# A change to a kernel

A Trainium2 kernel in raw Bass. Each change is traced through the code before it is run; then its result is given, and at the end why.

## The inputs

From the reference program:

~~~python
D_MODEL = 1024
BATCH = 1
SEQ = 256
DEPTH = 2
MOBA_HEADS = 8
HEAD_DIM = 64
MOBA_BLOCK = 256
MOBA_TOPK = 3
MOBA_Q_CHUNK = 16
MLA_HEADS = 8
MLA_Q_LORA = 384
MLA_KV_LORA = 256
MLA_NOPE = 64
MLA_ROPE = 32
MLA_V = 64
ROPE_THETA = 10000.0
DIFF_HEADS = 4
DIFF_QK = 64
DIFF_V = 2 * DIFF_QK
PLE_DIM = 256
Q_BLOCK = 128
NORM_EPS = 1e-5
NEG = -1e30
MOBA_W = MOBA_HEADS * HEAD_DIM
MLA_W = MLA_HEADS * MLA_V
DIFF_W = DIFF_HEADS * DIFF_V
DIFF_QK_W = DIFF_HEADS * 2 * DIFF_QK
IN_SIZES = (MOBA_W, MOBA_W, MOBA_W, MOBA_W,
            MLA_Q_LORA, MLA_KV_LORA, MLA_ROPE, MLA_W,
            DIFF_QK_W, DIFF_QK_W, DIFF_W, DIFF_W)
IN_WIDTH = sum(IN_SIZES)
N_BRANCH = 3
ALPHA = (2 * DEPTH) ** 0.25
BETA = (8 * DEPTH) ** -0.25
D_MIX = D_MODEL
GROUP_DIM = 64
W_A = D_MIX // 4
W_SSD = D_MIX // 2
W_CONF = D_MIX - W_A - W_SSD
A_CONV = 3
SSD_HEAD_DIM = 64
SSD_HEADS = W_SSD // SSD_HEAD_DIM
SSD_GROUPS = 2
SSD_STATE = 128
SSD_CONV = 4
SSD_CHUNK = 128
CONF_KERNEL = 31
def setup_inputs(seed=0):
    out = dict(first_inputs(seed))
    for name, value in second_inputs(seed + 1).items():
        if name != "x":
            out[name + "_2"] = value
    return out
def setup_inputs(seed=0):
    import zlib
    import numpy as np
    out = dict(_drawn_inputs(seed))
    spreads = {}
    factors = {'mla_q_norm_g': 8.0,
     'mla_kv_norm_g': 8.0,
     'diff_lambda': 2.862,
     'diff_subln_g': 8.0,
     'b_merge': 8.0,
     'conf_ln_g_2': 4.339,
     'conf_ln_b_2': 5.741,
     'norm_final_2': 8.107,
     'conv_ssd_b_2': 3.349,
     'ssd_norm_w_2': 3.432,
     'norm_ffn_2': 2.703}
    for name, (base, spread) in spreads.items():
        noise = np.random.default_rng([zlib.crc32(name.encode()), seed]).standard_normal(out[name].shape)
        drawn = base * np.exp(spread * noise) if base else spread * noise
        out[name] = __import__('jax').numpy.asarray(drawn.astype(out[name].dtype))
    for name, factor in factors.items():
        out[name] = (out[name] * factor).astype(out[name].dtype)
    return out
~~~

## The kernel

This version passes the check below. Parts that the changes do not touch are left out, as marked.

~~~python
from contextlib import ExitStack
import numpy as np
import concourse.bass as bass
from concourse import mybir
F32 = mybir.dt.float32
ACT = mybir.ActivationFunctionType
ALU = mybir.AluOpType
AX = mybir.AxisListType
P = 128
S = 256
TT = S // P
D = 1024
DT = D // P
LAYERS = 2
# ... lines 15 to 40 left out
Q_NM, Q_CA, Q_CS, Q_CSB, Q_DS, Q_NW, Q_CC, Q_CCB, Q_CG, Q_CB, Q_NF, Q_NL, Q_BC, P2_END = (
# ... lines 42 to 79 left out
    def at(self, turn, n):
        return turn * self.per + n
# ... lines 82 to 98 left out
    def wait_drained(self, eng, turn, name):
        g = self.index(name)
        s = self.drained[self.owner[g]]
        eng.wait_ge(s.h, s.at(turn, self.nth(g)))
# ... lines 103 to 105 left out
            self.wait_drained(eng, turn, self.names[g - BANKS])
        return g % BANKS
BATCHES = [("moba", 0), ("moba", 1), ("diff", 0), ("diff", 1), ("mla", 0), ("mla", 1)]
ORDER1 = [
# ... lines 110 to 116 stand in the diff
    ("az0", "v"), ("az1", "v"), ("V", 3), ("A", 4), ("bz0", "v"), ("bz1", "v"), ("B", 4),
    ("cz0", "v"), ("cz1", "v"), ("V", 4), ("A", 5), ("dn0", "v"), ("dn1", "v"),
    ("mg0", "a"), ("mg1", "a"), ("B", 5), ("mg2", "a"), ("mg3", "a"), ("V", 5),
] + [(f"ba{j}", "v") for j in range(4)] + [
# ... lines 121 to 124 left out
STEPS = ("A", "B", "V")
UNITS1 = (
# ... lines 127 to 132 left out
    + [x for n, w in enumerate(("w_a", "w_b", "w_c"))
# ... lines 134 to 138 left out
SPLIT1 = ([f"{h}{x}{n}" for h in "ad" for x in "qkv" for n in range(2)] + ["mc0", "mc1"]
          + [f"{z}z{n}" for z in "abc" for n in range(2)] + [f"mg{j}" for j in range(12)])
SPLIT2 = ["gg", "gv", "ac", "ax", "xb0", "xb1", "xb2", "xb3", "ab", "z0", "z1"]
KINDS1 = ["split" if name in ("w_in", "w_merge") and cols == 256 else "plain" for name, _, cols, _ in UNITS1]
assert KINDS1.count("split") == len(SPLIT1) and len(SPLIT1) % 2 == 0
# ... lines 144 to 152 stand in the diff
    return unit.rearrange("p (k t n) -> p t k n", t=2, n=P)[:, t]
def quarter(unit, k):
    return unit[:, k * 512:(k + 2) * 512]
def build_kernel(nc, a, out):
    ctx = ExitStack()
    with ctx:
# ... lines 159 to 164 left out
        def signal(name, per=0):
            return Signal(sem(name), per)
# ... lines 167 to 174 left out
        xT = sb("xT", [P, DT, S])
        m0 = ExitStack()
        xh = sb_r("x_high", [P, DT, S], m0)
        m0.close()
        sq = sb("sq", [P, DT, S])
# ... lines 180 to 202 left out
        peT = sb("peT", [P, 2, S], m1)
# ... lines 204 to 212 left out
        pleT, merged = aqk, dqk
# ... lines 214 to 217 left out
        cat = sb("cat", [P, DT, S], m2)
        rs2 = sb("rs2", [P, 4, S], m2)
        q2 = sb("q2", [P, P2_END], m2)
# ... lines 221 to 233 left out
        gc = sb("gc", [P, 2, S], m3)
        ap_ = sb("ap_", [P, 2, A_TAPS - 1 + S], m3)
        acs_b = sb("ac_sb", [P, 2, S], m3)
        ac_y = sb("ac_y", [P, 2, S], m3)
# ... lines 238 to 240 left out
        dtt = sb("dtt", [P, 8, TT * 8], m3)
        dtb = sb("dtb", [P, TT, 8, P], m3)
        acs = sb("acs", [P, TT, 8], m3)
# ... lines 244 to 247 left out
        yt = sb("yt", [P, 2, S], m3)
# ... lines 249 to 305 left out
        vlink = signal("vector_step", 34)
# ... lines 307 to 312 left out
        def views(b, n=2):
            return bank[b][:, :].rearrange("p (t s) -> p t s", t=n)
# ... lines 315 to 356 left out
        full2 = signal("group2_full", len(ORDER2))
        over_ready = signal("over_list_ready")
        @block.sync
        def _(sp):
# ... lines 361 to 373 left out
            for u, unit in enumerate(units2):
                s, n = slot_freed(kinds2, u) if u >= RING else (w_free, u + 1)
                sp.wait_ge(s.h, s.at(LAYERS, n))
# ... lines 377 to 424 left out
        d2v = signal("drained2_by_vector", sum(o == "v" for _, o in ORDER2))
        G2 = Groups(ORDER2, full2, d2a, d2v)
# ... lines 427 to 429 left out
        z_t = signal("gate_z_tanh", 2)
        dte, dtl, dta = signal("dt_exp", 1), signal("dt_ln", 1), signal("dt_done", 1)
        dtb_r = signal("dt_spread", 1)
# ... lines 433 to 440 stand in the diff
        ff_full, ff_t, ff_g, ff_h, ff_down = (signal(n) for n in (
            "ffn_full", "ffn_tanh", "ffn_gate_done", "ffn_h_ready", "ffn_down_done"))
        g_full, u_full, mo_t, mo_g, mo_h, hT_full, hT_ready = (signal(n, HS) for n in (
# ... lines 444 to 454 left out
        nrm = {n: signal("final_" + n) for n in ("sq", "full", "eps", "std", "rstd", "h")}
        fin_full = signal("result_full")
        @block.tensor
        def _(pe):
            owed = [None]
            def mm(dst, w, x, start, stop, share=False):
                ins = pe.matmul(dst, w, x, start=start, stop=stop, skip_group_check=share)
                if owed[0]:
                    ins.then_inc(owed[0].h, 1)
                    owed[0] = None
                return ins
# ... lines 466 to 497 left out
            def layer_body(layer):
# ... lines 499 to 505 left out
                def take(cols, k):
                    u = turn_to("plain")
                    s = landed[u % RING]
                    pe.wait_ge(s.h, s.at(layer, 16 * (u // RING + 1)))
                    return unit_view(u % RING, cols, k)
# ... lines 511 to 516 left out
                def begin(name):
                    return G1.wait_bank(pe, layer, name)
                def project(name, w, x, k, m=P, wait_x=None):
                    b = begin(name)
                    for t in range(2):
                        for kk in range(k):
                            if wait_x and t == 0 and kk % 2 == 0:
                                wait_x(kk // 2)
                            ins = mm(views(b)[0:m, t, :], w[:, kk, t * m:(t + 1) * m], x[:, kk, :],
                                     kk == 0, kk == k - 1)
                    ins.then_inc(full.h, 1)
# ... lines 528 to 591 left out
                for name, who in ORDER1:
# ... lines 593 to 609 left out
                    elif name == "ms":
                        G1.wait_drained(pe, layer, "mc2")
# ... lines 612 to 628 left out
                    elif name[:2] == "pl":
                        j = int(name[2])
                        if j == 0:
                            w = take(1024, 2)
                            G1.wait_drained(pe, layer, "pt")
# ... lines 634 to 638 left out
                    elif name[:1] == "r":
                        if name == "rk":
                            G1.wait_drained(pe, layer, "mc2")
# ... lines 642 to 681 left out
                    elif name[:2] == "ou":
                        project(name, take(256, 8), merged, 8, wait_x=None if name != "ou0" else (
                            lambda j: pe.wait_ge(mgd.h, mgd.at(layer, 5 + j))))
                    elif name[:2] == "pg":
                        project(name, take(256, 8), r1, 8, wait_x=None if name != "pg0" else (
# ... lines 687 to 696 left out
                    else:
                        split_project(begin(name), *take_split(name), wait_x if name == "aq0" else None)
# ... lines 699 to 712 left out
            def take(cols, k):
                u = turn_to("plain")
                unit_wait(pe, first_units + u)
                return unit_view(u % RING, cols, k)
# ... lines 717 to 723 left out
            def mixer(m):
                def begin(name):
                    return G2.wait_bank(pe, m, name)
                def project(name, w, x, k=DT):
                    b = begin(name)
                    for t in range(2):
                        for kk in range(k):
# ... lines 731 to 736 stand in the diff
                        if wait_x and kk % 2 == 0:
                            wait_x(kk // 2)
                        ins = mm(views(b)[:, t, :], ONES[width], src[:, kk, :], n == 0, n == len(tiles) - 1)
                    return ins
                for name, _ in ORDER2:
                    if name == "ms":
                        begin(name)
                        mean(name, sq, range(DT), wait_x=lambda j: pe.wait_ge(
                            sq_ready.h, sq_ready.at(m, j + 1))).then_inc(full2.h, 1)
                    elif name == "dt":
                        w = take(8, 8)
                        b = begin(name)
                        for t in range(TT):
                            for kk in range(DT):
                                ins = mm(bank[b][:, 8 * t:8 * t + 8], h[:, kk, t * P:(t + 1) * P],
                                         w[:, kk, :], kk == 0, kk == DT - 1)
                        ins.then_inc(full2.h, 1)
                    elif name == "acs":
                        pe.wait_ge(dta.h, dta.at(m, 1))
                        b = begin(name)
# ... lines 757 to 759 left out
                        mm(bank[b][:, 8:16], cst[:, C_TRI:C_TRI + P], x[:, 1, :], False, True).then_inc(
                            full2.h, 1)
                    elif name[:3] == "acb":
# ... lines 763 to 770 left out
                        ins.then_inc(full2.h, 1)
                    elif name[:2] == "xt":
# ... lines 773 to 778 left out
                        ins.then_inc(full2.h, 1)
                    elif name[:2] == "cb":
# ... lines 781 to 783 left out
                        b = begin(name)
                        mm(bank[b][:, 0:S], xc[:, 4 + g, 0:P], xc[:, 6 + g, :], True, True)
                        mm(bank[b][:, S:S + P], xc[:, 4 + g, P:S], xc[:, 6 + g, P:S], True, True).then_inc(full2.h, 1)
                    elif name in ("cm", "cv"):
                        s = cf_sum if name == "cm" else cf_sq
                        pe.wait_ge(s.h, s.at(m, 1))
                        begin(name)
                        mean(name, gc if name == "cm" else sq, (0, 1) if name == "cm" else (4, 5), 0, KV_LORA).then_inc(full2.h, 1)
                    elif name[:2] == "ys":
                        j = int(name[2])
                        if j == 0:
                            G2.wait_drained(pe, m, "xt1")
                        pe.wait_ge(em_r.h, em_r.at(m, 2 * j + 2))
                        b = begin(name)
# ... lines 798 to 801 left out
                        ins.then_inc(full2.h, 1)
                    elif name == "gn":
                        pe.wait_ge(yz_sq.h, yz_sq.at(m, 1))
                        begin(name)
                        mean(name, sq, (0, 1), 0, KV_LORA)
                        mean(name, sq, (2, 3), 1, KV_LORA).then_inc(full2.h, 1)
# ... lines 808 to 816 stand in the diff
                if n < 3:
                    G2.wait_drained(pe, n - 1, [f"wo{j}" for j in range(4) if G2.index(f"wo{j}") % BANKS == 0][0])
                for kk in range(DT):
                    if kk % 2 == 0:
                        pe.wait_ge(nrm["sq"].h, 4 * (n - 1) + kk // 2 + 1)
                    ins = mm(views(0)[:, 0, :], ONES[D], sq[:, kk, :], kk == 0, kk == DT - 1)
# ... lines 823 to 825 left out
            def down(w, x):
                for kk in range(2):
                    for t in range(DT):
# ... lines 829 to 855 left out
            down(take(1024, 2), hf[:, 0]).then_inc(ff_down.h, 1)
# ... lines 857 to 977 left out
        def _(act):
            def fn(dst, src, func, **kw):
                return nc.scalar.activation(dst, src, func, **kw)
# ... lines 981 to 1002 left out
            def layer_body(layer):
                def drain(name, dst, scale=1.0, rows=slice(0, P)):
                    b = G1.wait_full(act, layer, name)
                    copy(dst, views(b)[rows], scale).then_inc(dr_a.h, 1)
# ... lines 1007 to 1026 left out
                def after(name):
                    split1(layer, SPLIT1.index(name) + 2)
                def gate_tanh(names, first):
                    for i, name in enumerate(names):
# ... lines 1031 to 1033 left out
                        fn(tmp[:, i, :], bank[b][:, :], ACT.Tanh, scale=0.5).then_inc(z_tanh.h, 1)
# ... lines 1035 to 1046 left out
                drain("aq0", aqk[:, 0:2, :], scale)
                after("aq0")
                drain("aq1", aqk[:, 2:4, :], scale)
# ... lines 1050 to 1052 left out
                drain("av0", av[:, :, 0:S])
                after("av0")
                drain("av1", av[:, :, S:512])
                after("av1")
                act.wait_ge(lamp.h, lamp.at(layer, 1))
                fn(lam[:, 0:2], lam[:, 0:2], ACT.Exp).then_inc(lame.h, 1)
                exps(0)
                drain("dq0", dqk[:, 0:2, :], scale)
                after("dq0")
                drain("dq1", dqk[:, 2:4, :], scale)
                after("dq1")
                take_turned(0)
                after("dk0")
                after("dk1")
                take_y(0)
                exps(1)
                drain("dv0", dv[:, :, 0:S])
                after("dv0")
                drain("dv1", dv[:, :, S:512])
                after("dv1")
                take_turned(1)
                for i, name in enumerate(("mc0", "mc1")):
                    b = G1.wait_full(act, layer, name)
                    copy(cq[:, 2 * i:2 * i + 2, :], views(b))
                    fn(gates[:, 2 * i:2 * i + 2, :], views(b), ACT.Square).then_inc(dr_a.h, 1)
                take_y(1)
                exps(2)
                b = G1.wait_full(act, layer, "mc2")
# ... lines 1081 to 1091 stand in the diff
                for j in range(4):
# ... lines 1093 to 1100 stand in the diff
                take_turned(3)
                gate_tanh(("az0", "az1"), 0)
                take_y(3)
                act.wait_ge(y_ready.h, y_ready.at(layer, 4))
                fn(gates[:, 0:4, :], y[:, 8:12, :], ACT.Square).then_inc(dn_sq.h, 1)
# ... lines 1106 to 1112 left out
                fn(rstd[:, :, :], rstd[:, :, :], ACT.Sqrt).then_inc(dn_std.h, 1)
# ... lines 1114 to 1120 left out
                after("mg3")
                for j in range(4, 12):
                    merge_gate(j)
                for j in range(4):
                    drain(f"ou{j}", ou[:, 2 * j:2 * j + 2, :], 0.5)
                for j in range(4):
# ... lines 1127 to 1129 left out
                    fn(tmp[:, j % 2, :], bank[b][:, :], ACT.Tanh, scale=0.5).then_inc(dr_a.h, 1)
                    if j >= 2:
                        after(f"mg{8 + j}")
                for j in range(4):
# ... lines 1134 to 1137 left out
                    fn(sq[:, 2 * j:2 * j + 2, :], r1[:, 2 * j:2 * j + 2, :], ACT.Square).then_inc(ln_sq.h, 1)
                G1.wait_drained(act, layer, "lv")
                fn(rstd[:, 0, :], rstd[:, 0, :], ACT.Sqrt).then_inc(ln_std.h, 1)
                for t in range(DT):
                    act.wait_ge(normed.h, normed.at(layer, t + 1))
                    fn(xT[:, t, :], r1[:, t, :], ACT.Identity, bias=par[:, P_LB + t:P_LB + t + 1]).then_inc(
# ... lines 1144 to 1151 left out
            def after(m, name):
                i = m * (len(SPLIT2) + 2 * FD) + SPLIT2.index(name)
                def free(t):
                    if t == 0:
                        act.wait_ge(used.h, first_splits + i + 1)
                    else:
                        G2.wait_full(act, m, name)
                if i + 2 < len(split_at2):
                    split2(i + 2, free)
# ... lines 1161 to 1164 left out
            def mixer(m):
# ... lines 1166 to 1171 left out
                G2.wait_drained(act, m, "ms")
                fn(rs2[:, 0, :], rs2[:, 0, :], ACT.Sqrt).then_inc(std_ready.h, 1)
                high_parts(2 * m)
                b = G2.wait_full(act, m, "gg")
                fn(ta[:, 0], views(b), ACT.Tanh, scale=0.5).then_inc(d2a.h, 1)
                after(m, "gg")
                after(m, "gv")
                b = G2.wait_full(act, m, "ac")
                copy(acs_b[:, :, :], views(b)).then_inc(d2a.h, 1)
                after(m, "ac")
                after(m, "ax")
                act.wait_ge(pad0, 3)
                for j in range(4):
                    b = G2.wait_full(act, m, f"xb{j}")
                    copy(xp[:, 2 * j:2 * j + 2, SSD_TAPS - 1:], views(b)).then_inc(d2a.h, 1)
                    after(m, f"xb{j}")
                after(m, "ab")
                for j in range(4):
                    act.wait_ge(xc_half.h, xc_half.at(m, j + 1))
                    fn(xth[:, 2 * j:2 * j + 2, :], xc[:, 2 * j:2 * j + 2, :], ACT.Tanh).then_inc(xc_t.h, 1)
                act.wait_ge(dt_neg.h, dt_neg.at(m, 1))
                act.wait_ge(par2_in.h, par2_in.at(m, par2_in.per))
                fn(bc[:, 8:16], bc[:, 8:16], ACT.Exp)
# ... lines 1195 to 1221 stand in the diff
            def norm(n):
                for j in range(4):
                    if n < 3:
                        G2.wait_drained(act, n - 1, f"wo{j}")
                    square(j).then_inc(nrm["sq"].h, 1)
                act.wait_ge(nrm["eps"].h, n)
                fn(rs2[:, 0, :], rs2[:, 0, :], ACT.Sqrt).then_inc(nrm["std"].h, 1)
# ... lines 1229 to 1238 left out
            with act.Fori(0, FD // 2) as jj:
                for half in range(2):
                    act.wait_ge(ff_full.h, jj * 4 + (2 * half + 1))
                    fn(ta[:, half], views(2 * half), ACT.Tanh, scale=0.5).then_inc(ff_t.h, 1)
# ... lines 1243 to 1245 left out
            fn(ta[:, 0], views(0), ACT.Tanh, scale=0.5).then_inc(ff_t.h, 1)
# ... lines 1247 to 1251 left out
            fn(lg[:, :, 6, 0:1], lg[:, :, 5, 0:1], ACT.Exp).then_inc(rt_exp.h, 1)
# ... lines 1253 to 1258 left out
            def tanh(turn, s):
                act.wait_ge(g_full.h, turn * HS + s + 1)
                fn(ta[:, 0], views(0), ACT.Tanh, scale=0.5).then_inc(mo_t.h, 1)
# ... lines 1262 to 1316 left out
        def _(dve):
            link_at = [0, 0]
            def tt_(dst, x, z, op):
                return nc.vector.tensor_tensor(dst, x, z, op)
            def ts(dst, x, s1, s2=None, op0=ALU.mult, op1=None):
                if op1 is None:
                    return nc.vector.tensor_scalar(dst, x, s1, None, op0)
                return nc.vector.tensor_scalar(dst, x, s1, s2, op0, op1)
            def stt(dst, x, s1, z, op0, op1):
                return nc.vector.scalar_tensor_tensor(out=dst, in0=x, scalar=s1, in1=z, op0=op0, op1=op1)
            turn = [0]
            def link(ins):
                link_at[0] += 1
                ins.then_inc(vlink.h, 1)
                dve.wait_ge(vlink.h, vlink.at(turn[0], link_at[0]))
            def layer_body(layer):
                turn[0] = layer
                def drain(name, dst):
                    b = G1.wait_full(dve, layer, name)
                    nc.vector.tensor_copy(dst, views(b)).then_inc(dr_v.h, 1)
# ... lines 1337 to 1372 left out
                def x_low(i):
                    dve.wait_ge(xh_ready.h, xh_ready.at(layer, i + 1))
                    pair = slice(2 * i, 2 * i + 2)
                    tt_(xl[:, pair, :], xT[:, pair, :], xh[:, pair, :].bitcast(F32), ALU.subtract).then_inc(
# ... lines 1377 to 1384 left out
                drain("ak0", aqk[:, 4:6, :])
                drain("ak1", aqk[:, 6:8, :])
                dve.wait_ge(par_in.h, par_in.at(layer, par_in.per))
                ts(par2[:, 0:24], par[:, P_BM:P_BM + 24], 0.5).then_inc(halfb.h, 1)
# ... lines 1389 to 1396 left out
                drain("dk0", dqk[:, 4:6, :])
                drain("dk1", dqk[:, 6:8, :])
                softmax(1)
                softmax(2)
                b = G1.wait_full(dve, layer, "ms")
                ts(rstd[:, 0:2, :], views(b), 1e-6, None, ALU.add).then_inc(dr_v.h, 1)
# ... lines 1403 to 1438 left out
                for j in range(2):
                    b = G1.wait_full(dve, layer, f"dn{j}")
                    ts(rstd[:, 2 * j:2 * j + 2, :], views(b), 1e-5, None, ALU.add).then_inc(dr_v.h, 1)
# ... lines 1442 to 1448 left out
                for c, br in enumerate("abc"):
                    for j in range(4):
# ... lines 1451 to 1454 left out
                        if c == 0:
                            stt(dst, g, 1.0, views(b), ALU.add, ALU.mult).then_inc(dr_v.h, 1)
                            continue
                        u = tmp[:, j % 2, :].rearrange("p (t s) -> p t s", t=2)
                        stt(u, g, 1.0, views(b), ALU.add, ALU.mult).then_inc(dr_v.h, 1)
# ... lines 1460 to 1467 left out
                for j in range(4):
# ... lines 1469 to 1471 left out
                    stt(merged[:, 2 * j:2 * j + 2, :], u, 0.5, r1[:, 2 * j:2 * j + 2, :], ALU.mult, ALU.add).then_inc(
                        r2_ready.h, 1)
                b = G1.wait_full(dve, layer, "lm")
                for j in range(4):
                    pair = slice(2 * j, 2 * j + 2)
                    tt_(r1[:, pair, :], merged[:, pair, :], views(b)[:, 0:1, :].broadcast_to([P, 2, S]),
                        ALU.subtract).then_inc((centred if j < 3 else dr_v).h, 1)
                b = G1.wait_full(dve, layer, "lv")
                ts(rstd[:, 0, :], views(b)[:, 0, :], 1e-5, None, ALU.add).then_inc(dr_v.h, 1)
# ... lines 1481 to 1490 left out
            def low_part(k, n):
                dve.wait_ge(hh_ready.h, hh_ready.at(k, n + 1))
                pair = slice(2 * n, 2 * n + 2)
                tt_(hl[:, pair, :], h[:, pair, :], hh[:, pair, :].bitcast(F32), ALU.subtract).then_inc(
                    hl_ready.h, 1)
            def mixer(m):
                def drain(name):
                    return G2.wait_full(dve, m, name)
# ... lines 1499 to 1502 left out
                b = drain("ms")
                ts(rs2[:, 0, :], views(b)[:, 0, :], 1e-5, None, ALU.add).then_inc(d2v.h, 1)
# ... lines 1505 to 1515 left out
                b = drain("gv")
                G2.wait_drained(dve, m, "gg")
                stt(gp[:, :, CONF_TAPS - 1:], ta[:, 0], 1.0, views(b), ALU.add, ALU.mult).then_inc(d2v.h, 1)
                G2.wait_drained(dve, m, "gv")
                def conv(dsts, srcs, cols, bias, k0, k1):
                    for k in range(k0, k1):
                        for dst, src, c, bb in zip(dsts, srcs, cols, bias):
                            x = src[:, k:k + S]
                            if k == 0 and bb is not None:
                                ins = ts(dst, x, q2[:, c:c + 1], q2[:, bb:bb + 1], ALU.mult, ALU.add)
                            elif k == 0:
                                ins = ts(dst, x, q2[:, c:c + 1])
                            else:
                                ins = stt(dst, x, q2[:, c + k:c + k + 1], dst, ALU.mult, ALU.add)
# ... lines 1530 to 1532 left out
                def conf(k0, k1):
                    return conv([gc[:, t, :] for t in range(2)], [gp[:, t, :] for t in range(2)],
                                [Q_CC + CONF_TAPS * t for t in range(2)], [Q_CCB, Q_CCB + 1], k0, k1)
                link(conf(0, 16))
                b = drain("ax")
                G2.wait_drained(dve, m, "ac")
                tt_(ap_[:, :, A_TAPS - 1:], acs_b[:, :, :], views(b), ALU.mult).then_inc(d2v.h, 1)
                G2.wait_drained(dve, m, "ax")
# ... lines 1541 to 1546 stand in the diff
                    conv([xc[:, t, :] for t in (2 * j, 2 * j + 1)], [xp[:, t, :] for t in (2 * j, 2 * j + 1)],
                         [Q_CS + SSD_TAPS * t for t in (2 * j, 2 * j + 1)],
                         [Q_CSB + t for t in (2 * j, 2 * j + 1)], 0, SSD_TAPS).then_inc(xc_half.h, 1)
                    if j:
                        silu_x(m, j - 1)
                b = drain("dt")
                v2 = dtt[:, 0, :].rearrange("p (t e) -> p t e", t=TT)
                tt_(v2, bank[b][:, 0:16].rearrange("p (t e) -> p t e", t=TT),
# ... lines 1555 to 1560 stand in the diff
                dve.wait_ge(dt_w.h, dt_w.at(m, 1))
                link(ts(dtt[:, 5, :], dtt[:, 3, :], 1.0, None, ALU.is_equal))
                dve.wait_ge(dtl.h, dtl.at(m, 1))
                tt_(dtt[:, 4, :], dtt[:, 4, :], dtt[:, 5, :], ALU.add)
                link(stt(dtt[:, 3, :], dtt[:, 3, :], -1.0, dtt[:, 5, :], ALU.add, ALU.add))
                link(nc.vector.reciprocal(dtt[:, 3, :], dtt[:, 3, :]))
                link(tt_(dtt[:, 4, :], dtt[:, 4, :], dtt[:, 3, :], ALU.mult))
                link(tt_(dtt[:, 4, :], dtt[:, 4, :], dtt[:, 2, :], ALU.mult))
                link(stt(dtt[:, 6, :], dtt[:, 0, :], 0.0, dtt[:, 4, :], ALU.max, ALU.add))
                stt(dtt[:, 7, :].rearrange("p (t e) -> p t e", t=TT),
                    dtt[:, 6, :].rearrange("p (t e) -> p t e", t=TT), -1.0,
                    bc[:, 8:16].unsqueeze(1).broadcast_to([P, TT, 8]), ALU.mult, ALU.mult).then_inc(dta.h, 1)
# ... lines 1573 to 1588 stand in the diff
                    mask = cst[:, C_MASKT:C_MASKT + S]
                    for t in range(2):
                        e = 2 * j + t
                        stt(em[:, e, 0:S], views(b)[:, t, :], acs[:, 0, e:e + 1], mask, ALU.subtract, ALU.add)
                        ins = stt(em[:, e, S:384], views(b)[:, t, P:S], acs[:, 1, e:e + 1], mask[:, 0:P],
                                  ALU.subtract, ALU.add)
                    ins.then_inc(d2v.h, 1)
                for t in range(TT):
                    b = drain(f"xt{t}")
# ... lines 1598 to 1612 stand in the diff
                        k = 2 * j + t
                        ins = stt(cat[:, 2 + k, :], xc[:, k, :], q2[:, Q_DS + k:Q_DS + k + 1], views(b)[:, t, :],
                                  ALU.mult, ALU.add)
# ... lines 1616 to 1639 stand in the diff
                G2.wait_drained(dve, m, "wo3")
            def silu_x(m, j):
                dve.wait_ge(xc_t.h, xc_t.at(m, j + 1))
                stt(xc[:, 2 * j:2 * j + 2, :], xth[:, 2 * j:2 * j + 2, :], 1.0, xc[:, 2 * j:2 * j + 2, :],
                    ALU.add, ALU.mult).then_inc(xc_done.h, 1)
            def norm(n, dst, w):
                dve.wait_ge(nrm["full"].h, n)
                ts(rs2[:, 0, :], views(0)[:, 0, :], 1e-5, None, ALU.add).then_inc(nrm["eps"].h, 1)
                dve.wait_ge(nrm["std"].h, n)
                link(nc.vector.reciprocal(rs2[:, 0, :], rs2[:, 0, :]))
                for t in range(DT):
                    ins = stt(dst[:, t, :], xT[:, t, :], q2[:, w + t:w + t + 1], rs2[:, 0, :], ALU.mult, ALU.mult)
# ... lines 1652 to 1664 left out
            with dve.Fori(0, FD // 2) as jj:
                for half in range(2):
                    dve.wait_ge(ff_t.h, jj * 2 + (half + 1))
                    stt(tb[:, half], ta[:, half], 1.0, views(2 * half), ALU.add, ALU.mult).then_inc(ff_g.h, 1)
                    dve.wait_ge(ff_g.h, jj * 2 + (half + 1))
                    dve.wait_ge(ff_full.h, jj * 4 + (2 * half + 2))
                    stt(hf[:, half], tb[:, half], 0.5, views(2 * half + 1), ALU.mult, ALU.mult).then_inc(ff_h.h, 1)
            dve.wait_ge(ff_t.h, FD)
            stt(tb[:, 0], ta[:, 0], 1.0, views(0), ALU.add, ALU.mult).then_inc(ff_g.h, 1)
            dve.wait_ge(ff_g.h, FD)
            dve.wait_ge(ff_full.h, 2 * FD)
            stt(hf[:, 0], tb[:, 0], 0.5, views(1), ALU.mult, ALU.mult).then_inc(ff_h.h, 1)
# ... lines 1677 to 1695 left out
            tt_(lg[:, :, 5, 0:1], lg[:, :, 4, 1:2], lg[:, :, 4, 0:1], ALU.subtract).then_inc(rt_top.h, 1)
# ... lines 1697 to 1726 left out
            ts(over_n[:, :], over[:, 2, 0:4], float(EXPERTS - 1), None, ALU.min).then_inc(over_ready.h, 1)
# ... lines 1728 to 1730 left out
            def silu_gate(turn, s):
                dve.wait_ge(mo_t.h, turn * HS + s + 1)
                stt(tb[:, 0], ta[:, 0], 1.0, views(0), ALU.add, ALU.mult).then_inc(mo_g.h, 1)
# ... lines 1734 to 1737 left out
            def low(turn, q, s=0):
                u = [n for n, kind in enumerate(KINDS_E) if kind == "split"][q]
                for k in (0, 2):
                    dve.wait_ge(eh_done.h, turn * 56 + s * 8 + (2 * q + k // 2 + 1))
                    tt_(quarter(ewl[:, q % 2], k), quarter(ring_e[:, slot_e(u)], k),
                        quarter(ewh[:, q % 2], k).bitcast(F32), ALU.subtract).then_inc(ev_done.h, 1)
            def gathered_low(turn, half):
                dve.wait_ge(xg_ready.h, xg_ready.at(turn, half + 1))
                part = slice(4 * half, 4 * half + 4)
                tt_(xgl[:, part, :], views(5 + half, 4), xgh[:, part, :].bitcast(F32), ALU.subtract).then_inc(
# ... lines 1748 to 1801 left out
        def _(pool):
# ... lines 1803 to 1812 left out
            def low(slot, q_slot, hi_at):
                for t in range(2):
                    pool.wait_ge(hi_done.h, hi_at + t)
                    nc.gpsimd.tensor_tensor(half_of(wlo[:, q_slot, :], t), half_of(ring[:, slot, :], t),
                                            half_of(whi[:, q_slot, :], t).bitcast(F32), ALU.subtract).then_inc(
# ... lines 1818 to 1820 left out
            with pool.Fori(0, LAYERS) as layer:
                pool.wait_ge(x_ready.h, x_ready.at(layer, DT))
# ... lines 1823 to 1830 left out
            for m in range(LAYERS):
# ... lines 1832 to 1838 left out
                pool.dma_start(q2[:, :], a["params2"][m, :, :]).then_inc(par2_in.h, 16)
# ... lines 1840 to 1848 left out
            def low_e(turn, q, s=0):
                u = [n for n, kind in enumerate(KINDS_E) if kind == "split"][q]
                for k in (0, 2):
                    pool.wait_ge(eh_done.h, turn * 56 + s * 8 + (2 * q + k // 2 + 1))
                    nc.gpsimd.tensor_tensor(quarter(ewl[:, q % 2], k), quarter(ring_e[:, slot_e(u)], k),
                                            quarter(ewh[:, q % 2], k).bitcast(F32), ALU.subtract).then_inc(
# ... lines 1855 to 1905 left out
~~~

## The check

Each version is built for the chip and then run in the instruction-level simulator with its race detector on. The run must end, and the outputs must be finite and agree with the reference within bounds. A version can fail by a data race, a semaphore race, a deadlock, NaN or inf, wrong values, a read of memory that it has not written, or a refusal by the build. The simulator fills memory that was never written with NaN and refuses most reads of bytes that still belong to an earlier tile.

## Change 1, to the kernel above

~~~diff
--- before.py
+++ after.py
@@ -110,7 +110,7 @@
     ("aq0", "a"), ("aq1", "a"), ("ak0", "v"), ("ak1", "v"), ("av0", "a"), ("av1", "a"), ("A", 0),
     ("dq0", "a"), ("dq1", "a"), ("B", 0), ("dk0", "v"), ("dk1", "v"), ("V", 0), ("A", 1),
     ("dv0", "a"), ("dv1", "a"), ("B", 1), ("mc0", "a"), ("mc1", "a"), ("V", 1), ("A", 2),
-    ("mc2", "a"), ("ms", "v"), ("B", 2), ("pt", "a"), ("pl0", "a"), ("pl1", "a"), ("pl2", "a"),
+    ("mc2", "a"), ("pt", "a"), ("pl0", "a"), ("pl1", "a"), ("ms", "v"), ("B", 2), ("pl2", "a"),
     ("pl3", "a"), ("V", 2), ("A", 3), ("uq0", "a"), ("uq1", "a"), ("uq2", "a"), ("uq3", "a"),
     ("rk", "v"), ("rq0", "v"), ("rq1", "v"), ("kn0", "a"), ("kn1", "a"), ("kn2", "a"),
     ("kn3", "a"), ("rq2", "v"), ("rq3", "v"), ("mv0", "v"), ("mv1", "v"), ("B", 3),
@@ -144,9 +144,9 @@
 SPLIT_AT = [u for u, kind in enumerate(KINDS1) if kind == "split"]
 ORDER2 = ([("ms", "v"), ("gg", "a"), ("gv", "v"), ("ac", "a"), ("ax", "v")]
           + [(f"xb{j}", "a") for j in range(4)]
-          + [("dt", "v"), ("ab", "v"), ("z0", "v"), ("z1", "v"), ("acs", "v")]
+          + [("dt", "v"), ("ab", "v"), ("cm", "v"), ("z0", "v"), ("z1", "v"), ("cv", "v"), ("acs", "v")]
           + [(f"acb{j}", "v") for j in range(4)]
-          + [("xt0", "v"), ("xt1", "v"), ("cb0", "a"), ("cb1", "a"), ("cm", "v"), ("cv", "v"),
+          + [("xt0", "v"), ("xt1", "v"), ("cb0", "a"), ("cb1", "a"),
              ("ys0", "v"), ("ys1", "v"), ("gn", "v")]
           + [(f"wo{j}", "v") for j in range(4)])
 def half_of(unit, t):
@@ -433,8 +433,8 @@
         em_exp, em_r = signal("decay_exp", 4), signal("decay_cb", 4)
         cf_sum, cf_sq, cf_std, cf_half, cf_t, cf_done = (signal(n, 1) for n in (
             "conf_conv", "conf_squares", "conf_std", "conf_scaled", "conf_tanh", "conf_done"))
-        yz_r, yz_sq, yz_std, yn_done = (signal(n, 1) for n in (
-            "yz_ready", "yz_squares", "yz_std", "yn_done"))
+        yz_r, yz_sq, yz_std, yn_done = (signal(n, k) for n, k in (
+            ("yz_ready", 1), ("yz_squares", 1), ("yz_std", 1), ("yn_done", 2)))
         x_up = signal("x_updated")
         pad0 = sem("pads_cleared")
         b1_end = (LAYERS + 1) * DT
@@ -731,6 +731,15 @@
                             ins = mm(views(b)[:, t, :], w[:, kk, t * P:(t + 1) * P], x[:, kk, :],
                                      kk == 0, kk == k - 1)
                     ins.then_inc(full2.h, 1)
+                def project_out(name, w):
+                    b = begin(name)
+                    for t in range(2):
+                        for n, kk in enumerate((0, 1, 6, 7, 2, 3, 4, 5)):
+                            if name == "wo0" and t == 0 and kk in (2, 4):
+                                pe.wait_ge(yn_done.h, yn_done.at(m, kk // 2))
+                            ins = mm(views(b)[:, t, :], w[:, kk, t * P:(t + 1) * P], cat[:, kk, :],
+                                     n == 0, n == DT - 1)
+                    ins.then_inc(full2.h, 1)
                 def mean(name, src, tiles, t=0, width=D, wait_x=None):
                     b = G2.index(name) % BANKS
                     for n, kk in enumerate(tiles):
@@ -808,9 +817,8 @@
                     elif name[:2] == "wo":
                         if name == "wo0":
                             G2.wait_drained(pe, m, "ab")
-                            pe.wait_ge(yn_done.h, yn_done.at(m, 1))
                             pe.wait_ge(cf_done.h, cf_done.at(m, 1))
-                        project(name, take(256, 8), cat)
+                        project_out(name, take(256, 8))
                     else:
                         split_project(begin(name), *take_split(full2), wait_h(2 * m) if name == "gg" else None)
             def norm(n):
@@ -1081,11 +1089,13 @@
                 copy(cq[:, 4, :], views(b)[:, 0, :])
                 fn(gates[:, 4, :], views(b)[:, 0, :], ACT.Square)
                 copy(kr[HD:MLA_D, :], views(b)[HD:MLA_D, 1, :]).then_inc(dr_a.h, 1)
+                drain("pt", peT[:, :, :])
+                for j in range(2):
+                    drain(f"pl{j}", pleT[:, 2 * j:2 * j + 2, :])
                 G1.wait_drained(act, layer, "ms")
                 fn(rstd[:, 0:2, :], rstd[:, 0:2, :], ACT.Sqrt).then_inc(ms_std.h, 1)
                 take_turned(2)
-                drain("pt", peT[:, :, :])
-                for j in range(4):
+                for j in range(2, 4):
                     drain(f"pl{j}", pleT[:, 2 * j:2 * j + 2, :])
                 take_y(2)
                 exps(3)
@@ -1093,8 +1103,8 @@
                     drain(f"uq{j}", qb[0:MLA_D, 2 * j:2 * j + 2, :], MLA_D ** -0.5, slice(0, MLA_D))
                 for j in range(4):
                     drain(f"kn{j}", kb[0:HD, 2 * j:2 * j + 2, :], 1.0, slice(0, HD))
-                after("mc0")
-                after("mc1")
+                    if j % 2:
+                        after(f"mc{j // 2}")
                 act.wait_ge(kroped.h, kroped.at(layer, 1))
                 copy(kb[HD:MLA_D, :, :], kr[HD:MLA_D, :].unsqueeze(1).broadcast_to([ROPE, HEADS, S])).then_inc(
                     kall.h, 1)
@@ -1195,27 +1205,27 @@
                 fn(dtt[:, 2, :], dtt[:, 1, :], ACT.Exp).then_inc(dte.h, 1)
                 act.wait_ge(dt_w.h, dt_w.at(m, 1))
                 fn(dtt[:, 4, :], dtt[:, 3, :], ACT.Ln).then_inc(dtl.h, 1)
+                G2.wait_drained(act, m, "cm")
+                fn(sq[:, 4:6, :], gc[:, :, :], ACT.Square).then_inc(cf_sq.h, 1)
                 for j in range(2):
                     b = G2.wait_full(act, m, f"z{j}")
                     if j == 0:
                         G2.wait_drained(act, m, "gv")
                     fn(ta[:, j], views(b), ACT.Tanh, scale=0.5).then_inc(z_t.h, 1)
+                G2.wait_drained(act, m, "cv")
+                fn(rs2[:, 1, :], rs2[:, 1, :], ACT.Sqrt).then_inc(cf_std.h, 1)
+                act.wait_ge(cf_half.h, cf_half.at(m, 1))
+                fn(yt[:, :, :], gc[:, :, :], ACT.Tanh).then_inc(cf_t.h, 1)
                 for j in range(4):
                     G2.wait_drained(act, m, f"acb{j}")
                     fn(em[:, 2 * j:2 * j + 2, :], em[:, 2 * j:2 * j + 2, :], ACT.Exp).then_inc(em_exp.h, 1)
                 for g in range(2):
                     b = G2.wait_full(act, m, f"cb{g}")
                     copy(cbm[:, g, :], bank[b][:, 0:384]).then_inc(d2a.h, 1)
-                G2.wait_drained(act, m, "cm")
-                fn(sq[:, 4:6, :], gc[:, :, :], ACT.Square).then_inc(cf_sq.h, 1)
-                G2.wait_drained(act, m, "cv")
-                fn(rs2[:, 1, :], rs2[:, 1, :], ACT.Sqrt).then_inc(cf_std.h, 1)
                 act.wait_ge(yz_r.h, yz_r.at(m, 1))
                 fn(sq[:, 0:4, :], cat[:, 2:6, :], ACT.Square).then_inc(yz_sq.h, 1)
                 G2.wait_drained(act, m, "gn")
                 fn(rs2[:, 2:4, :], rs2[:, 2:4, :], ACT.Sqrt).then_inc(yz_std.h, 1)
-                act.wait_ge(cf_half.h, cf_half.at(m, 1))
-                fn(yt[:, :, :], gc[:, :, :], ACT.Tanh).then_inc(cf_t.h, 1)
                 if m == 0:
                     after(m, "z0")
                     after(m, "z1")
@@ -1541,6 +1551,7 @@
                 conv([ac_y[:, t, :] for t in range(2)], [ap_[:, t, :] for t in range(2)],
                      [Q_CA + A_TAPS * t for t in range(2)], [None, None], 0, A_TAPS).then_inc(vlink.h, 1)
                 link_at[0] += 1
+                ac_link = list(link_at)
                 conf(16, CONF_TAPS).then_inc(cf_sum.h, 1)
                 for j in range(4):
                     G2.wait_drained(dve, m, f"xb{j}")
@@ -1555,6 +1566,11 @@
                     bc[:, 0:8].unsqueeze(1).broadcast_to([P, TT, 8]), ALU.add).then_inc(d2v.h, 1)
                 G2.wait_drained(dve, m, "dt")
                 stt(dtt[:, 1, :], dtt[:, 0, :], -1.0, dtt[:, 0, :], ALU.mult, ALU.min).then_inc(dt_neg.h, 1)
+                b = drain("ab")
+                dve.wait_ge(vlink.h, vlink.at(LAYERS, ac_link[0]))
+                tt_(cat[:, 0:2, :], views(b), ac_y[:, :, :], ALU.mult).then_inc(d2v.h, 1)
+                b = drain("cm")
+                tt_(gc[:, :, :], gc[:, :, :], views(b)[:, 0:1, :].broadcast_to([P, 2, S]), ALU.subtract).then_inc(d2v.h, 1)
                 dve.wait_ge(dte.h, dte.at(m, 1))
                 ts(dtt[:, 3, :], dtt[:, 2, :], 1.0, None, ALU.add).then_inc(dt_w.h, 1)
                 silu_x(m, 3)
@@ -1573,16 +1589,23 @@
                 dve.wait_ge(dta.h, dta.at(m, 1))
                 nc.vector.tensor_copy(dtb[:, :, :, :].rearrange("p t e k -> p (t e) k"),
                                       dtt[:, 7, :].unsqueeze(2).broadcast_to([P, TT * 8, P])).then_inc(dtb_r.h, 1)
-                b = drain("ab")
-                dve.wait_ge(vlink.h, vlink.at(LAYERS, link_at[0]))
-                tt_(cat[:, 0:2, :], views(b), ac_y[:, :, :], ALU.mult).then_inc(d2v.h, 1)
                 for j in range(2):
                     b = drain(f"z{j}")
                     dve.wait_ge(z_t.h, z_t.at(m, j + 1))
                     stt(sz[:, 2 * j:2 * j + 2, :], ta[:, j], 1.0, views(b), ALU.add, ALU.mult).then_inc(d2v.h, 1)
+                b = drain("cv")
+                ts(rs2[:, 1, :], views(b)[:, 0, :], 1e-5, None, ALU.add).then_inc(d2v.h, 1)
                 b = drain("acs")
                 nc.vector.tensor_copy(acs[:, :, :], bank[b][:, 0:16].rearrange("p (t e) -> p t e", t=TT)).then_inc(
                     d2v.h, 1)
+                dve.wait_ge(cf_std.h, cf_std.at(m, 1))
+                link(nc.vector.reciprocal(rs2[:, 1, :], rs2[:, 1, :]))
+                for t in range(2):
+                    ins = stt(gc[:, t, :], gc[:, t, :], q2[:, Q_CG + t:Q_CG + t + 1], rs2[:, 1, :], ALU.mult, ALU.mult)
+                link(ins)
+                for t in range(2):
+                    ins = ts(gc[:, t, :], gc[:, t, :], q2[:, Q_CB + t:Q_CB + t + 1], None, ALU.add)
+                ins.then_inc(cf_half.h, 1)
                 G2.wait_drained(dve, m, "acs")
                 for j in range(4):
                     b = drain(f"acb{j}")
@@ -1598,15 +1621,13 @@
                     tt_(xdt[:, t, :].rearrange("p (e d) -> p e d", d=HD),
                         bank[b][:, :].rearrange("p (e d) -> p e d", d=HD),
                         dtt[:, 6, 8 * t:8 * t + 8].unsqueeze(2).broadcast_to([P, 8, HD]), ALU.mult).then_inc(d2v.h, 1)
+                dve.wait_ge(cf_t.h, cf_t.at(m, 1))
+                stt(cat[:, 6:8, :], yt[:, :, :], 1.0, gc[:, :, :], ALU.add, ALU.mult).then_inc(cf_done.h, 1)
                 for j in range(4):
                     dve.wait_ge(em_exp.h, em_exp.at(m, j + 1))
                     G2.wait_drained(dve, m, f"cb{j // 2}")
                     tt_(em[:, 2 * j:2 * j + 2, :], em[:, 2 * j:2 * j + 2, :],
                         cbm[:, j // 2:j // 2 + 1, :].broadcast_to([P, 2, 384]), ALU.mult).then_inc(em_r.h, 1)
-                b = drain("cm")
-                tt_(gc[:, :, :], gc[:, :, :], views(b)[:, 0:1, :].broadcast_to([P, 2, S]), ALU.subtract).then_inc(d2v.h, 1)
-                b = drain("cv")
-                ts(rs2[:, 1, :], views(b)[:, 0, :], 1e-5, None, ALU.add).then_inc(d2v.h, 1)
                 for j in range(2):
                     b = drain(f"ys{j}")
                     for t in range(2):
@@ -1616,24 +1637,15 @@
                     ins.then_inc(d2v.h, 1)
                 G2.wait_drained(dve, m, "ys1")
                 stt(cat[:, 2:6, :], sz[:, :, :], 0.5, cat[:, 2:6, :], ALU.mult, ALU.mult).then_inc(yz_r.h, 1)
-                dve.wait_ge(cf_std.h, cf_std.at(m, 1))
-                link(nc.vector.reciprocal(rs2[:, 1, :], rs2[:, 1, :]))
-                for t in range(2):
-                    ins = stt(gc[:, t, :], gc[:, t, :], q2[:, Q_CG + t:Q_CG + t + 1], rs2[:, 1, :], ALU.mult, ALU.mult)
-                link(ins)
-                for t in range(2):
-                    ins = ts(gc[:, t, :], gc[:, t, :], q2[:, Q_CB + t:Q_CB + t + 1], None, ALU.add)
-                ins.then_inc(cf_half.h, 1)
                 b = drain("gn")
                 ts(rs2[:, 2:4, :], views(b), 1e-5, None, ALU.add).then_inc(d2v.h, 1)
                 dve.wait_ge(yz_std.h, yz_std.at(m, 1))
-                link(nc.vector.reciprocal(rs2[:, 2:4, :], rs2[:, 2:4, :]))
-                for t in range(4):
-                    ins = stt(cat[:, 2 + t, :], cat[:, 2 + t, :], q2[:, Q_NW + t:Q_NW + t + 1], rs2[:, 2 + t // 2, :],
-                              ALU.mult, ALU.mult)
-                ins.then_inc(yn_done.h, 1)
-                dve.wait_ge(cf_t.h, cf_t.at(m, 1))
-                stt(cat[:, 6:8, :], yt[:, :, :], 1.0, gc[:, :, :], ALU.add, ALU.mult).then_inc(cf_done.h, 1)
+                for g in range(2):
+                    link(nc.vector.reciprocal(rs2[:, 2 + g, :], rs2[:, 2 + g, :]))
+                    for t in (2 * g, 2 * g + 1):
+                        ins = stt(cat[:, 2 + t, :], cat[:, 2 + t, :], q2[:, Q_NW + t:Q_NW + t + 1], rs2[:, 2 + g, :],
+                                  ALU.mult, ALU.mult)
+                    ins.then_inc(yn_done.h, 1)
                 for j in range(4):
                     b = drain(f"wo{j}")
                     tt_(xT[:, 2 * j:2 * j + 2, :], xT[:, 2 * j:2 * j + 2, :], views(b), ALU.add).then_inc(d2v.h, 1)
~~~

### Trace

1. Diff in order.
- ORDER1: `ms`, `B2` move behind `pt`, `pl0`, `pl1`; PSUM group indices shift.
- ORDER2: `cm` after `ab`, `cv` after `z1`; bank rotation changes.
- `yn_done` gets per 2.
- New `project_out`: reads `cat` in order 0,1,6,7,2,3,4,5 with two waits.
- `wo` branch calls it and drops its own `yn_done` wait.
- Act layer: `pt`, `pl0`, `pl1` drained before the `ms` wait; `after("mc0")`, `after("mc1")` placed at kn1 and kn3.
- Act mixer: Square of `gc`, Sqrt of `rs2[:, 1]` and Tanh to `yt` move up.
- DVE mixer: `ac_link`; `ab` and `cm` drains, `cv` drain, `gc` scaling and the `cat[:, 6:8]` write move up; the group norm is split by g.

2. ORDER1 counting. Names run mc0 12, mc1 13, mc2 14, pt 15, pl0 16, pl1 17, ms 18, pl2 19, pl3 20, uq0 21, if the steps A/B/V are not counted as groups (`Groups` is left out). Act's own order is still mc2, pt, pl0..pl3, and `ms` stays in the same place in DVE's order, so both drain counters agree with the new list. Does PE stall? `pl0` needs `pt` drained; Act reaches that drain after `mc2` alone. `ms` needs `mc2` drained, done. Act then waits `ms`, which DVE drains after `softmax(2)`; that needs `exps(2)`, issued by Act before `mc2`. No cycle. Had Act kept its old place for `pt`, it would have blocked at `ms`; the moved drains remove that.

3. Buffers of the early drains. `pleT` is `aqk`; `pl0`, `pl1` write tiles 0:4. Are the moba scores still reading them? Only batches 0 and 1 are moba; A0 and A1 precede A2, and Act has already passed `exps(2)`. PE matmuls complete in program order, so those reads are over. `peT` is written once and read by `pl*`, which wait for `pt`. Weight takes: `ms` is a mean over ones, so moving it should not disturb the take order; its full body is left out.

4. `after` calls. j=1 gives mc0, j=3 gives mc1: the same split order, once each. Could Act block inside mc0's call while PE needs kn2 drained? The call prepares az0, whose ring unit comes after the kv weights. At kn1 full, PE has already taken the kv unit, so earlier units are released. Only a very shallow ring would make az0 wait for mv1. RING and the unit list are left out; the printed lines show no such cycle.

5. ORDER2 indices: ms 0, gg 1, gv 2, ac 3, ax 4, xb0..3 5-8, dt 9, ab 10, cm 11, z0 12, z1 13, cv 14, acs 15, acb 16-19, xt 20-21, cb 22-23, ys 24-25, gn 26, wo 27-30. The wo indices are unchanged, so the `% BANKS == 0` choice in `norm` is unchanged. BANKS is left out. DVE's drains run ms, gv, ax, dt, ab, cm, z0, z1, cv, acs, acb, xt, ys, gn, wo: exactly the list. Act's run gg, ac, xb, cb: also exact.

6. Run of the waits. PE at `cm` needs `cf_sum`, incremented by `conf(16, CONF_TAPS)` before the xb convolutions, no dependence on z. DVE: `dt_neg`, drain ab, drain cm, then wait `dte`. Act: Exp needs `dt_neg` only, Ln needs `dt_w`, then cm drained, Square. `dt_w` follows DVE's cm drain, and that drain does not need Act's Ln. PE at `cv` needs `cf_sq`, which Act issues before the z tanhs. DVE z0 needs `z_t`; PE has issued z0 before `cv`. DVE `cv`, then `acs` (PE had `dta` earlier), then `cf_std`. Act gives `cf_std` after cv drained and then waits `cf_half`; DVE gives that before acb0. Act's em Exps follow. DVE waits `cf_t` after xt1, already free to arrive. With 7 banks, acb2 reuses cm and xt1 reuses cv; with 4, acs reuses cm and acb2 reuses cv: both drained earlier in DVE order. No cycle for either.

7. Data in `gc`. PE reads it after `cf_sum`. DVE's subtract waits for cm full, so that read is done and its own convolution is complete. Act's Square waits for cm drained. DVE's scaling waits `cf_std`, which follows Square on Act and cv drained; the overwrite is ordered. The second step sits behind `link(ins)`. Tanh waits `cf_half`, and the final `stt` waits `cf_t`, which implies `gc` was complete. The VectorE skill page warns that same-engine read-after-write needs a semaphore; each chain here has one.

8. `sq[:, 4:6]`: the last reader before the write is the `ms` mean; Act waited for ms drained. For m=1, cv of m=0 is long finished. `yt`: the m=0 reader is DVE, followed by wo drains before m=1. `rs2[:, 1]` is separate from rows 0 and 2:4.

9. `ac_link`. `list(link_at)` copies after the increment, so element 0 counts the ac convolution itself. The wait `vlink.at(LAYERS, ac_link[0])` is met only once DVE's increments up to that one are in; all are DVE's, in order. The old wait used a larger count, but ac_y's last write is number `ac_link[0]`. `cat[:, 0:2]` in m=1 overwrites what wo of m=0 read; DVE waited wo3 drained.

10. `project_out`. For wo0, t=0, kk=2 waits `at(m, 1)`, kk=4 waits `at(m, 2)`: values 1, 2 for m=0; 3, 4 for m=1. DVE increments once per g, after tiles 2,3 then 4,5. kk 0,1 rest on ab drained, 6,7 on `cf_done`. start at n==0, stop at n==7; all eight tiles are used once. t=1 and wo1..3 come later in PE order. Operands are the same type as before.

11. Split norm. Reciprocal of row 2, link, two `stt`, increment; then row 3. Both rows follow `yz_std`. `stt` on `cat` overwrites what Act squared before `yz_std`. Links grow by one per mixer; `link` counts them itself. A hard-coded count of the mixer's links would have to be in a left-out line.

12. Does any unseen line lean on `cf_done` or `yn_done` to reload `q2`? The Pool lines before `pool.dma_start(q2...)` are left out. `norm(n)` still reads `q2` after the mixer, so a reload guard on either signal would already be too early; a later signal is what that use calls for.

13. Weighing. No fault found. The riskiest new access is PE's read of `cat[:, 2:6]` in pieces, closed by `pe.wait_ge(yn_done.h, yn_done.at(m, kk // 2))` with per 2; next is the early `gc` overwrite, closed by the `cf_std` wait. The residual risk is a ring stall in the earlier `after("mc0")` or an unseen user of a changed signal. The forecast is that it should pass.

Verdict before the run: it passes the check (chance of passing: 86 in 100).

### Result

The version passed the check.

## Why change 1 passed

A near version failed with a data race:

~~~text
RaceCondition: Single-core race (core 0)
READ(dtt) without proper synchronization with prior op WRITE(dtt) which is DVE instruction #494, but this READ is only synchronized with DVE instructions through #493.
Prior Instruction I-8380 : DVE TensorTensor wait:S[group2_full]>=10 out=[dt.float32@dtt_set:[[128, 128], [1, 16]]] in=[dt.float32@bank1_set:[[512, 128], [1, 16]], dt.float32@q2_set+146:[[162, 128], [0, 2], [1, 8]]] op=AluOpType.add  update:S[drained2_by_vector]++1
[cut]
~~~

From that version to this one (the hunks that bear on the fault; 3 others are left out):

~~~diff
--- before.py
+++ after.py
@@ -1560,6 +1561,4 @@
                     if j:
                         silu_x(m, j - 1)
-                b = drain("cm")
-                tt_(gc[:, :, :], gc[:, :, :], views(b)[:, 0:1, :].broadcast_to([P, 2, S]), ALU.subtract).then_inc(d2v.h, 1)
                 b = drain("dt")
                 v2 = dtt[:, 0, :].rearrange("p (t e) -> p t e", t=TT)
@@ -1568,4 +1567,9 @@
                 G2.wait_drained(dve, m, "dt")
                 stt(dtt[:, 1, :], dtt[:, 0, :], -1.0, dtt[:, 0, :], ALU.mult, ALU.min).then_inc(dt_neg.h, 1)
+                b = drain("ab")
+                dve.wait_ge(vlink.h, vlink.at(LAYERS, ac_link[0]))
+                tt_(cat[:, 0:2, :], views(b), ac_y[:, :, :], ALU.mult).then_inc(d2v.h, 1)
+                b = drain("cm")
+                tt_(gc[:, :, :], gc[:, :, :], views(b)[:, 0:1, :].broadcast_to([P, 2, S]), ALU.subtract).then_inc(d2v.h, 1)
                 dve.wait_ge(dte.h, dte.at(m, 1))
                 ts(dtt[:, 3, :], dtt[:, 2, :], 1.0, None, ALU.add).then_inc(dt_w.h, 1)
@@ -1586,7 +1590,4 @@
                 nc.vector.tensor_copy(dtb[:, :, :, :].rearrange("p t e k -> p (t e) k"),
                                       dtt[:, 7, :].unsqueeze(2).broadcast_to([P, TT * 8, P])).then_inc(dtb_r.h, 1)
-                b = drain("ab")
-                dve.wait_ge(vlink.h, vlink.at(LAYERS, link_at[0]))
-                tt_(cat[:, 0:2, :], views(b), ac_y[:, :, :], ALU.mult).then_inc(d2v.h, 1)
                 for j in range(2):
                     b = drain(f"z{j}")
~~~

The place most easily broken is the drain order on the vector engine. `wait_drained` waits on one counter per owner: `eng.wait_ge(s.h, s.at(turn, self.nth(g)))`. It therefore means "this group is drained" only if that engine drains in `ORDER2`'s order. The vector groups there run ms, gv, ax, dt, ab, cm: dt is fourth, cm sixth.

The near version drained cm before dt, and ab only after the `dtb` copy. Its `ORDER2` is not printed, but the message's `group2_full>=10` keeps dt the tenth group, so cm did not stand ahead of it in the list. Its fourth `d2v` increment in a mixer came from the `gc` subtraction. `G2.wait_drained(dve, m, "dt")` could therefore be met by that subtraction alone, with the dt add still in flight, and the next `stt` read `dtt[:, 0, :]` with nothing ordering it after that add. The message fits: the write is #494, waits `group2_full>=10` (dt is the tenth group) and updates `drained2_by_vector`; the read is synchronized only through #493, likely that subtraction.

Here the drains run dt, ab, cm, so the fourth increment is the add's own and the wait covers it. The counter meaning comes from the code. That same-engine read-after-write needs a semaphore is stated by the VectorE page, and the message enforces it.

The early ab drain stays safe through `vlink.at(LAYERS, ac_link[0])`, which counts the `ac_y` convolution itself.

On a chip. No chip run of this version is shown, and a pass in the simulator leaves that open.

The trace in hindsight. The forecast was right. Step 5 decided it: it compared the vector engine's drain sequence with `ORDER2` and found "exactly the list", the property the near version lacked. It did not say what a mismatch would do, and step 13 ranked the pieced read of `cat[:, 2:6]` as riskiest instead.

Step 6 is false in "Exp needs `dt_neg` only": Act also waits `par2_in.at(m, par2_in.per)`.

The near run puts dt, index 9, in bank1, which excludes step 6's case "With 7 banks"; 4 still fits.

Steps 4, 5, 6 and 12 leaned on left-out lines (ring and unit list, `BANKS`, reload guards). The pass settles the doubts about a ring stall and a fixed vlink count for this simulated run.

To carry over. When drains move in a kernel whose waits count drains per engine, list each engine's drains in issue order against the group list, since one swap lets a wait be met by another group's increment.
